# A change to a kernel

A Trainium2 kernel in raw Bass. Each change is traced through the code before it is run; then its result is given, and at the end why.

## The inputs

From the reference program:

~~~python
D_MODEL = 1024
BATCH = 1
SEQ = 256
DEPTH = 2
HEAD_DIM = 64
N_HEADS_A = D_MODEL // (2 * HEAD_DIM)
N_HEADS_B = D_MODEL // (2 * HEAD_DIM)
N_HEADS_C = D_MODEL // (2 * HEAD_DIM)
A_WIDTH = N_HEADS_A * HEAD_DIM
B_WIDTH = N_HEADS_B * HEAD_DIM
HYB_IN = 3 * A_WIDTH + 3 * B_WIDTH + N_HEADS_B
DIFF_QK = 2 * N_HEADS_C * HEAD_DIM
DIFF_V = N_HEADS_C * 2 * HEAD_DIM
D_FF = 2816
CONV_WIDTH = 3
ROPE_THETA = 10000.0
DILATED_PATTERNS = ((128, 1), (512, 4), (2048, 16))
BLOCK_Q = 128
NORM_EPS = 1e-6
SUBLN_EPS = 1e-5
N_EVEN = (DEPTH + 1) // 2
N_ODD = DEPTH // 2
GRID_W = 64
CTX_LEN = 256
N_EVEN_2 = (DEPTH + 1) // 2
N_ODD_2 = DEPTH // 2
BLK = 128
A_HEADS = 4
A_DIM = 128
A_WIDTH_2 = A_HEADS * A_DIM
A_CHUNK = 64
B_HEADS = 8
B_KV = 2
B_WIN = 128
C_HEADS = 8
C_KV = 2
D_HEADS = 8
NA_ROWS = 8
NA_COLS = 16
MIX_WIDTH = A_WIDTH_2 + B_HEADS * HEAD_DIM
EPS = 1e-6
NEG = -1e30
EVEN_COLS = sum(EVEN_SPLITS)
ODD_COLS = sum(ODD_SPLITS)
f32 = jnp.float32
def setup_inputs(seed=0):
    out = dict(first_inputs(seed))
    for name, value in second_inputs(seed + 1).items():
        if name != "x":
            out[name + "_2"] = value
    return out
def setup_inputs(seed=0):
    import zlib
    import numpy as np
    out = dict(_drawn_inputs(seed))
    spreads = {}
    factors = {'final_norm': 2.917,
     'diff_subln': 4.789,
     'ffn_conv_b': 7.195,
     'norm_g_2': 8.0,
     'ffn_conv_b_2': 8.0,
     'mlstm_head_g_2': 22.856,
     'swa_qk_g_2': 8.0,
     'swa_sink_2': 8.0,
     'gqa_qk_g_2': 8.0,
     'na_qk_g_2': 8.0,
     'na_rpb_2': 21.46}
    for name, (base, spread) in spreads.items():
        noise = np.random.default_rng([zlib.crc32(name.encode()), seed]).standard_normal(out[name].shape)
        drawn = base * np.exp(spread * noise) if base else spread * noise
        out[name] = jnp.asarray(drawn.astype(out[name].dtype))
    for name, factor in factors.items():
        out[name] = (out[name] * factor).astype(out[name].dtype)
    return out
~~~

## The kernel

This version passes the check below. Parts that the changes do not touch are left out, as marked.

~~~python
import math
from contextlib import ExitStack
import numpy as np
import concourse.bass as bass
from concourse import mybir
ALU = mybir.AluOpType
ACT = mybir.ActivationFunctionType
F32 = mybir.dt.float32
F32R = mybir.dt.float32r
AX_X = mybir.AxisListType.X
P = 128
D = 1024
# ... lines 13 to 29 left out
WIDTHS = dict(ident=128, negflip=128, dilated=512, causal=256, window=1024, nbhood=512, later=128, earlier=128,
# ... lines 31 to 37 left out
def constants():
    c = {k: np.zeros((P, w), np.float32) for k, w in WIDTHS.items()}
    c["ident"][:] = np.eye(P)
# ... lines 41 to 43 left out
    count = ((delta >= 0) & (delta <= 128)).astype(int) + ((delta >= 0) & (delta % 4 == 0)) + ((delta >= 0) & (delta % 16 == 0))
    dil = np.where(count > 0, -np.log(np.maximum(count, 1)), BIG_NEG).astype(np.float32)
# ... lines 46 to 73 left out
        self.name, self.eng, self.sem, self.noted, self.n = name, eng, sem, noted, 0
# ... lines 75 to 81 left out
def program(nc, io, out, known, noted, debug=None):
    with ExitStack() as ctx:
# ... lines 84 to 132 left out
        psum = [ctx.enter_context(nc.psum_tensor(f"bank{i}", [P, 512], F32)) for i in range(8)]
        def sem(name):
            return ctx.enter_context(nc.semaphore(name))
        tensor_done, vector_done, scalar_done, gpsimd_done = sem("tensor_done"), sem("vector_done"), sem("scalar_done"), sem("gpsimd_done")
# ... lines 137 to 146 left out
        SEM = {"T": tensor_done, "V": vector_done, "A": scalar_done, "G": gpsimd_done}
        def done(*step):
            return known.get(step, 0)
# ... lines 150 to 152 left out
        ident = const("ident")
# ... lines 154 to 159 left out
        def pick(n, row, rows=slice(0, P)):
            return const("ident", row, row + 1, rows).to_broadcast([n, P])
# ... lines 162 to 232 left out
        add_up("1.0 ffn up", io["ffn_w_up"][0], io["ada_w_2"][0])
        add_down_halves("1.0 ffn down", io["ffn_w_down"][0], [ADA_N - 2, ADA_N - 1])
        add_proj("1.1 in", io["diff_w_qkv"][0], QKV_CUTS)
        add_out("1.1 out", io["diff_w_out"][0])
        add_up("1.1 ffn up", io["ffn_w_up"][1], io["ada_w_2"][1])
        add_down_halves("1.1 ffn down", io["ffn_w_down"][1], [2 * ADA_N - 2, 2 * ADA_N - 1])
        add_proj("2.0 in", io["even_w_in_2"][0], EVEN_CUTS)
        add_proj("2.0 out", io["w_out_2"][0], OUT_CUTS)
        add_up("2.0 ffn up", io["ffn_up_2"][0])
        add_down_halves("2.0 ffn down", io["ffn_down_2"][0])
        add_proj("2.1 in", io["odd_w_in_2"][0], ODD_CUTS)
        add_out("2.1 out", io["w_out_2"][1])
        add_up("2.1 ffn up", io["ffn_up_2"][1])
        add_down_halves("2.1 ffn down", io["ffn_down_2"][1])
# ... lines 247 to 255 left out
            i.then_inc(tensor_done, T.one(("T", "half", m)))
# ... lines 257 to 266 left out
                    A.eng.wait_ge(tensor_done, done("T", "half", m - HIGHS))
# ... lines 268 to 273 left out
                                    ALU.subtract).then_inc(gpsimd_done, G.one(("G", "low", m)))
        def product(T, out_, left, right, first, last):
            (lh, ll), (rh, rl) = left, right
            T.eng.matmul(out_, lh, rh, start=first, stop=False)
            T.eng.matmul(out_, ll, rh, start=False, stop=False)
            return T.eng.matmul(out_, lh, rl, start=False, stop=last)
        def fence(E, phase):
            for o in "TVA":
                if o != E.name:
                    E.eng.wait_ge(SEM[o], done(o, "end", phase))
        XN = [work[:, 0:1024], work[:, 1024:2048], work[:, 2048:3072], work[:, 3072:4096]]
        def squares_A(A, ph, parts):
            for step, bank, t, a, b in parts:
                A.eng.wait_ge(SEM[step[0]], done(*step))
                for c in range(a, b, 512):
                    A.eng.activation(psum[bank][:, 0:512], xt[:, t, c:c + 512], ACT.Square, scale=D ** -0.5,
                                     accum_out=stat[:, 2 * t + c // 512:2 * t + c // 512 + 1]).then_inc(scalar_done, A.one(("A", ph, "squares", step[3])))
                    A.eng.wait_ge(scalar_done, A.n)
        def rstd_V(V, ph, tiles):
            t0, n = tiles[0], len(tiles)
            s2 = stat[:, 2 * t0:2 * t0 + 2 * n].rearrange("p (t h) -> p t h", h=2)
            V.eng.wait_ge(vector_done, V.n)
            V.eng.scalar_tensor_tensor(out=stat[:, 16:16 + n], in0=s2[:, :, 0], scalar=EPS, in1=s2[:, :, 1], op0=ALU.add, op1=ALU.add).then_inc(vector_done, V.one())
            V.eng.wait_ge(vector_done, V.n)
            V.eng.reciprocal(stat[:, 16:16 + n], stat[:, 16:16 + n]).then_inc(vector_done, V.one(("V", ph, "inverse")))
            V.eng.wait_ge(scalar_done, done("A", ph, "rstd"))
        def rstd_A(A, ph, tiles):
            n = len(tiles)
            A.eng.wait_ge(vector_done, done("V", ph, "inverse"))
            A.eng.activation(stat[:, 24:24 + n], stat[:, 16:16 + n], ACT.Sqrt).then_inc(scalar_done, A.one(("A", ph, "rstd")))
        def norm_A(A, ph, tiles):
            rstd_A(A, ph, tiles)
            A.eng.wait_ge(scalar_done, A.n)
            for j in range(1, len(tiles), 2):
                A.eng.activation(XN[j], xt[:, tiles[j], :], ACT.Copy, scale=stat[:, 24 + j:25 + j]).then_inc(scalar_done, A.one(("A", ph, "xn", j)))
        def norm_V(V, ph, tiles):
            rstd_V(V, ph, tiles)
            for j in range(0, len(tiles), 2):
                V.eng.tensor_scalar(XN[j], xt[:, tiles[j], :], stat[:, 24 + j:25 + j], None, ALU.mult).then_inc(vector_done, V.one(("V", ph, "xn", j)))
        def norm_T(T, ph, tiles):
            for j in range(len(tiles)):
                e = "VA"[j % 2]
                T.eng.wait_ge(SEM[e], done(e, ph, "xn", j))
                for k in range(KT):
                    i = T.eng.transpose(psum[k][:, j * P:(j + 1) * P], XN[j][:, k * P:(k + 1) * P], ident)
                    if j == len(tiles) - 1:
                        i.then_inc(tensor_done, T.one(("T", ph, "k", k)))
# ... lines 321 to 326 stand in the diff
            for e, step in free:
                T.eng.wait_ge(SEM[e], done(*step))
            for j, t in enumerate(LAT):
                T.eng.wait_ge(vector_done, done("V", x_ph, "x", 2 * half + j))
                for k in range(4 * half, 4 * half + 4):
                    i = T.eng.transpose(turned_k(k)[:, j * P:(j + 1) * P], xt[:, t, k * P:(k + 1) * P], ident)
            i.then_inc(tensor_done, T.one(("T", ph, "turned", half)))
# ... lines 334 to 343 stand in the diff
            V.eng.tensor_scalar(stat[:, 16:18], s2[:, :, 0], EPS, None, ALU.add).then_inc(vector_done, V.one(("V", ph, "first")))
            V.eng.wait_ge(scalar_done, done("A", ph, "root"))
            V.eng.reciprocal(stat[:, 24:26], stat[:, 24:26]).then_inc(vector_done, V.one(("V", ph, "inverse")))
            V.eng.wait_ge(tensor_done, done("T", ph, "rstd"))
            V.eng.tensor_copy(spread[:, 0:SEQ], psum[SPREAD][:, 0:SEQ]).then_inc(vector_done, V.one())
            V.eng.wait_ge(vector_done, V.n)
            for k in range(KT + 1):
                if k < KT:
                    a, b = which(k, 1)
                    V.eng.scalar_tensor_tensor(out=turned_k(k), in0=turned_k(k), scalar=a, in1=spread[:, 0:SEQ],
                                               op0=ALU.mult, op1=ALU.mult).then_inc(vector_done, V.one(("V", ph, "features", k)))
                if k >= 1:
                    q = k - 1
                    a, b = which(q, 1)
                    V.eng.wait_ge(scalar_done, done("A", ph, "high", q))
                    high = nTh[:, q, span(LAT)].bitcast(F32)
                    if b is None:
                        V.eng.tensor_tensor(nTl[:, q, span(LAT)], turned_k(q), high, ALU.subtract).then_inc(vector_done, V.one(("V", ph, "low", q)))
                    else:
                        V.eng.scalar_tensor_tensor(out=nTl[:, q, span(LAT)], in0=turned_k(q), scalar=b, in1=high,
                                                   op0=ALU.add, op1=ALU.subtract).then_inc(vector_done, V.one(("V", ph, "low", q)))
        def front_A(A, ph, x_ph, which, next_ph):
            A.eng.wait_ge(vector_done, done("V", ph, "first"))
            A.eng.wait_ge(scalar_done, done("A", x_ph, "squares", 3))
            for j, t in enumerate(LAT):
                A.eng.activation(stat[:, 24 + j:25 + j], stat[:, 2 * t + 1:2 * t + 2], ACT.Sqrt, bias=stat[:, 16 + j:17 + j]).then_inc(scalar_done, A.one(("A", ph, "root")))
            if x_ph == "setup":
                ahead(A, first_half[next_ph] + 1)
            for k in range(KT):
                a, b = which(k, 1)
                A.eng.wait_ge(vector_done, done("V", ph, "features", k))
                if b is None:
                    A.eng.activation(nTh[:, k, span(LAT)], turned_k(k), ACT.Copy).then_inc(scalar_done, A.one(("A", ph, "high", k)))
                else:
                    A.eng.activation(nTh[:, k, span(LAT)], turned_k(k), ACT.Identity, bias=b).then_inc(scalar_done, A.one(("A", ph, "high", k)))
                if x_ph == "setup" and k in (1, 3, 5):
                    ahead(A, first_half[next_ph] + 2 + k // 2)
                if x_ph != "setup" and k % 4 == 3:
                    ahead(A, first_half[next_ph] + HIGHS - 1 + k // 4)
        def norm_evac_V(V, ph, tiles, which):
            n = len(tiles) * P
            for k in range(KT + 1):
                if k < KT:
                    V.eng.wait_ge(tensor_done, done("T", ph, "k", k))
                    for s in sorted({t // 2 for t in tiles}):
                        lo = [j for j, t in enumerate(tiles) if t // 2 == s][0] * P
                        dst, src = TMP[k % 2][:, lo:lo + SEQ], psum[k][:, lo:lo + SEQ]
# ... lines 391 to 405 left out
                A.eng.activation(nTh[:, k, span(tiles)], TMP[k % 2][:, 0:len(tiles) * P], ACT.Copy).then_inc(scalar_done, A.one(("A", ph, "high", k)))
# ... lines 407 to 412 left out
        def proj_T(T, ph, cuts, pieces, banks, between, normed=None, gates=None):
            for c, (a, b) in enumerate(cuts):
                mine = [p for p in pieces if p["c"] == c]
                for h4 in range(4):
                    wh, wl, m = take_half(T)
                    half, q = h4 // 2, h4 % 2
                    for p in mine:
                        bank = p["n"] % banks
# ... lines 421 to 423 left out
                        elif h4 == 0 and bank == 4 and gates is not None:
                            T.eng.wait_ge(scalar_done, done("A", gates, "gates"))
                        elif h4 == 0 and normed is not None:
                            T.eng.wait_ge(vector_done, done("V", normed, "features", bank))
                        for kk in range(2):
# ... lines 429 to 432 left out
                            i = product(T, psum[bank][:, 0:b - a], (nTh[:, k, tok], nTl[:, k, tok]), (wh[:, kk, :], wl[:, kk, :]), k == 0, k == KT - 1)
# ... lines 434 to 438 left out
                            i.then_inc(tensor_done, T.one(("T", ph, "piece", p["n"])))
# ... lines 440 to 449 left out
                    E.eng.wait_ge(tensor_done, done("T", ph, "piece", p["n"]))
# ... lines 451 to 457 left out
                        E.eng.activation(to, view(src), func).then_inc(E.sem, E.one(("A", ph, "piece", p["n"])))
# ... lines 459 to 464 left out
        def residual_V(V, ph, parts, gated, first=0, end=None):
            for n, (step, bank, t, a, b) in list(enumerate(parts))[first:end]:
                V.eng.wait_ge(tensor_done, done(*step))
                src = psum[bank][:, 0:b - a]
# ... lines 469 to 536 left out
        def turn_T(T, ph, groups, g, banks, needs):
# ... lines 538 to 543 left out
            for j, s in enumerate(srcs):
                i = T.eng.transpose(psum[banks[g % len(banks)]][:, j * P:(j + 1) * P], s, ident)
            i.then_inc(tensor_done, T.one(("T", ph, "turn", g)))
        def turns_T(T, ph, groups, banks=tuple(range(8)), needs=()):
# ... lines 548 to 554 left out
                E.eng.wait_ge(tensor_done, done("T", ph, "turn", g))
# ... lines 556 to 565 left out
                    E.eng.activation(dst, src, ACT.Copy, scale=scale).then_inc(E.sem, E.one(("A", ph, "turn", g)))
# ... lines 567 to 569 left out
        def att_T(T, ph, jobs):
            n = len(jobs)
            for s in range(n + OUT):
                if s < n:
# ... lines 574 to 577 left out
                    bank = psum[s % 3]
                    for (a, b, terms) in j["scores"]:
                        for m, (l, r) in enumerate(terms):
                            i = T.eng.matmul(bank[:, a:b], l, r, start=(m == 0), stop=(m == len(terms) - 1))
                    i.then_inc(tensor_done, T.one(("T", ph, "scores", s)))
                if 0 <= s - TURN < n:
# ... lines 584 to 587 left out
                    for c in range(jobs[q]["n"] // P):
                        i = T.eng.transpose(psum[3 + q % 2][:, c * P:(c + 1) * P], PB[q % NB][:, c * P:(c + 1) * P], ident)
                    i.then_inc(tensor_done, T.one(("T", ph, "turn", q)))
# ... lines 591 to 604 left out
                    i.then_inc(tensor_done, T.one(("T", ph, "out", q)))
# ... lines 606 to 612 left out
                    V.eng.wait_ge(tensor_done, done("T", ph, "scores", s))
                    mn = mxs[:, s % NB:s % NB + 1]
                    if s >= NB:
                        V.eng.wait_ge(tensor_done, done("T", ph, "turn", s - NB))
# ... lines 617 to 649 left out
        def att_A(A, ph, jobs, aside={}):
            n = len(jobs)
            for s in range(n + CLOSE):
# ... lines 653 to 668 left out
                    A.eng.wait_ge(tensor_done, done("T", ph, "turn", q))
                    if q >= NB:
                        A.eng.wait_ge(tensor_done, done("T", ph, "out", q - NB))
                    m = jobs[q]["n"]
                    A.eng.activation(PTB[q % NB][:, 0:m], psum[3 + q % 2][:, 0:m], ACT.Copy).then_inc(scalar_done, A.one(("A", ph, "turned", q)))
                if 0 <= s - CLOSE < n and jobs[s - CLOSE]["close"] is not None:
                    q = s - CLOSE
                    src_cols, dst, _ = jobs[q]["close"]
                    A.eng.wait_ge(tensor_done, done("T", ph, "out", q))
# ... lines 678 to 691 left out
        def in_banks(pieces, banks):
            held = {}
            for p in pieces:
                p["bank"] = banks[p["n"] % len(banks)]
                p["held"] = held.get(p["bank"])
                held[p["bank"]] = p
            return pieces
        def in_T(T, ph, cuts, pieces, normed, between={}):
            for c, (a, b) in enumerate(cuts):
                mine = [p for p in pieces if p["c"] == c]
                for h4 in range(parts(cuts[c])):
                    wh, wl, m = take_half(T)
                    for p in mine:
                        bank = p["bank"]
# ... lines 706 to 708 left out
                        elif h4 == 0:
                            T.eng.wait_ge(vector_done, done("V", normed, "features", bank))
                        each = KT // parts(cuts[c])
                        for kk in range(each):
# ... lines 713 to 716 left out
                            i = product(T, psum[bank][:, 0:b - a], (nTh[:, k, tok], nTl[:, k, tok]), (wh[:, kk, :], wl[:, kk, :]), k == 0, k == KT - 1)
# ... lines 718 to 722 left out
                            i.then_inc(tensor_done, T.one(("T", ph, "piece", p["n"])))
# ... lines 724 to 726 left out
        def in_read(E, ph, cuts, pieces, dst, direct, after):
            taken = first_half[ph] + HIGHS
            for c in range(len(cuts)):
                mine = [p for p in pieces if p["c"] == c]
                for h4 in range(parts(cuts[c])):
                    whole = h4 == parts(cuts[c]) - 1
                    taken += 1
                    for p in mine:
                        bank = psum[p["bank"]]
                        if whole and c in direct:
                            direct[c](E, ph, p, bank)
                        elif whole and p["reader"] == E.name:
                            E.eng.wait_ge(tensor_done, done("T", ph, "piece", p["n"]))
                            to, view, func = dst(c, p["t"], p["a"], p["b"])
                            if E.name == "V":
                                E.eng.tensor_copy(to, view(bank[:, 0:p["b"] - p["a"]])).then_inc(vector_done, E.one(("V", ph, "piece", p["n"])))
                            else:
                                E.eng.activation(to, view(bank[:, 0:p["b"] - p["a"]]), func).then_inc(scalar_done, E.one(("A", ph, "piece", p["n"])))
# ... lines 745 to 750 left out
        def out_T(T, ph, tiles, banks, free, left, ready, gates=None, early=None):
# ... lines 752 to 774 left out
                                i.then_inc(tensor_done, T.one(("T", ph, "piece", n)))
# ... lines 776 to 783 left out
                                V.eng.wait_ge(tensor_done, done("T", ph, "piece", n))
# ... lines 785 to 792 left out
        def out_A(A, ph, tiles, banks, gates=None):
            for r in range(2):
                if r == 1 and gates is not None:
                    gates(A)
                for c in range(2):
                    for q in range(2):
                        for j, t in enumerate(tiles):
                            n = len(tiles) * c + j
                            last = j == len(tiles) - 1
                            if r == 1 and q == 1:
                                if n == 0:
                                    A.eng.activation(stat[:, 32:33], const("ident", 0, 1), ACT.Sqrt).then_inc(scalar_done, A.one())
                                A.eng.wait_ge(vector_done, done("V", ph, "x", n))
                                A.eng.activation(psum[banks[n]][:, :], xt[:, t, c * 512:c * 512 + 512], ACT.Square, scale=D ** -0.5,
                                                 accum_out=stat[:, 2 * t + c:2 * t + c + 1]).then_inc(scalar_done, A.one(("A", ph, "squares", n)))
# ... lines 808 to 810 left out
        SCORES, TURNED, SUMMED = (4, 5), 6, 7
# ... lines 812 to 820 left out
        def pair_T(T, ph, steps, way):
# ... lines 822 to 826 left out
            def turn(q, heads):
# ... lines 828 to 830 left out
                for x in heads:
                    for c in range(n // P):
                        at = (x * n if len(heads) == 2 else 0) + c * P
                        i = T.eng.transpose(psum[TURNED][:, at:at + P], way["probs"](buffer(way, q, x), n)[:, c * P:(c + 1) * P], ident)
                i.then_inc(tensor_done, T.one(("T", ph, "turn", q, heads[-1])))
                turned[0] = ("A", ph, "turned", q, heads[-1])
            for s in range(len(steps) + RP):
                if way["wide"] and is_pair(steps, s - RT):
                    turn(s - RT, (0, 1) if steps[s - RT]["n"] <= 256 else (0,))
                if is_side(steps, s):
# ... lines 841 to 844 left out
                    for x, src in enumerate(j["side"]):
                        i = T.eng.transpose(psum[TURNED][:, x * P:(x + 1) * P], src, ident)
                    i.then_inc(tensor_done, T.one(("T", ph, "side", s)))
                    turned[0] = ("V", ph, "side", s) if j["low"] is not None else ("A", ph, "side", s)
                elif is_pair(steps, s):
# ... lines 850 to 859 left out
                    for (a, b, terms), (_, _, others) in zip(j["heads"][0]["scores"], j["heads"][1]["scores"]):
# ... lines 861 to 864 left out
                                    i.then_inc(tensor_done, T.one(("T", ph, "scores", s, x)))
# ... lines 866 to 892 left out
                    i.then_inc(tensor_done, T.one(("T", ph, "out", q)))
                    T.note(("T", ph, "sum", j["group"]))
                yield
        def pair_V(V, ph, steps, way, aside={}):
            RT, RP = way["RT"], way["RP"]
            for s in range(len(steps) + RP):
                if is_pair(steps, s):
                    j = steps[s]
                    if is_pair(steps, s - RT - 1):
                        V.eng.wait_ge(tensor_done, done("T", ph, "turn", s - RT - 1, 1))
                    for x, head in enumerate(j["heads"]):
                        b = buffer(way, s, x)
                        mn = mxs[:, b:b + 1]
                        bank = psum[SCORES[x]][:, 0:j["n"]]
                        V.eng.wait_ge(tensor_done, done("T", ph, "scores", s, x))
                        if j["mask"] is not None:
                            V.eng.tensor_tensor_reduce(out=way["probs"](b, j["n"]), in0=bank, in1=j["mask"],
                                                       scale=1.0, scalar=(3e38 if head["sink"] is None else head["sink"]), op0=ALU.add, op1=ALU.min,
                                                       accum_out=mn).then_inc(vector_done, V.one(("V", ph, "read", s, x)))
                        else:
                            V.eng.tensor_reduce(mn, bank, AX_X, ALU.min).then_inc(vector_done, V.one())
# ... lines 914 to 950 left out
        def pair_A(A, ph, steps, way, aside={}):
# ... lines 952 to 954 left out
                A.eng.wait_ge(tensor_done, done("T", ph, "turn", q, heads[-1]))
                if steps[q]["tile"] is not None:
                    A.eng.wait_ge(tensor_done, done("T", ph, "sum", steps[q]["group"] - 2))
                    to = way["both"](steps[q]["group"])[heads[0]].rearrange("p (c t q) -> p c t q", t=2, q=P)[:, :, steps[q]["tile"], :]
# ... lines 959 to 961 left out
                    A.eng.wait_ge(tensor_done, done("T", ph, "out", q - 2))
                to = way["turned"](q)[:, heads[0] * n:(heads[-1] + 1) * n]
                A.eng.activation(to, psum[TURNED][:, 0:len(heads) * n], ACT.Copy).then_inc(scalar_done, A.one(("A", ph, "turned", q, heads[-1])))
            for s in range(len(steps) + RP):
# ... lines 966 to 970 left out
                        A.eng.wait_ge(tensor_done, done("T", ph, "turn", s - RT - 1, 1))
# ... lines 972 to 983 left out
                    A.eng.wait_ge(tensor_done, done("T", ph, "side", s))
# ... lines 985 to 994 left out
                if is_pair(steps, s - RP) and steps[s - RP]["close"] is not None:
                    q = s - RP
                    cols, dst, _ = steps[q]["close"]
                    A.eng.wait_ge(tensor_done, done("T", ph, "out", q))
                    A.eng.activation(dst, psum[SUMMED][:, cols], ACT.Copy).then_inc(scalar_done, A.one())
                    if steps[q]["squares"] is not None:
                        A.eng.activation(steps[q]["squares"], psum[SUMMED][:, cols], ACT.Square, scale=P ** -0.5).then_inc(scalar_done, A.one())
                    A.note(("A", ph, "group", steps[q]["group"]))
                yield
        def head_pairs(jobs):
            out_ = []
            for e, o in zip(jobs[0::2], jobs[1::2]):
                out_.append(dict(n=e["n"], mask=e["mask"], heads=[dict(scores=j["scores"], sink=j["sink"], factor=j["factor"], v=j["v"], out=j["out"][1:]) for j in (e, o)],
                                 open=e["open"], group=e["group"], close=o["close"], squares=o["squares"], needs=(), value_needs=(), tile=None))
# ... lines 1009 to 1016 left out
        def jobs_of_pairs(heads, tiles, tile0, scores, n, mask, sink_of, values, dst):
            jobs = []
            group = 0
            for pair in range(heads // 2):
                for ti, t in enumerate(tiles):
                    for par in range(2):
                        h = 2 * pair + par
                        lastj = ti == len(tiles) - 1 and par == 1
                        jobs.append(dict(
                            n=n(t), scores=scores(h, t), mask=mask(t), sink=sink_of(h), factor=None, v=values(h, t),
                            out=(None, slice(64 * par, 64 * par + 64), slice(ti * P, (ti + 1) * P), True, True, False),
                            open=(ti == 0 and par == 0), group=group, needs=(), value_needs=(), squares=None,
# ... lines 1029 to 1031 left out
        WITH_ADA = ("1.0 ffn up", "1.1 ffn up")
        def up_bank(ph, f, u, n):
            return psum[f % 4][:, u * n:(u + 1) * n] if ph in WITH_ADA else psum[2 * (f % 4) + u][:, 0:n]
        def up_T(T, ph, lo, n, ada, normed):
            tile = 0
            T.eng.wait_ge(vector_done, done("V", normed, "features", 0))
            for f in range(FC):
# ... lines 1039 to 1055 left out
                for _ in range(ADA_AFTER[f] if ada else 0):
# ... lines 1057 to 1073 left out
                A.eng.wait_ge(tensor_done, done("T", ph, "up", f))
# ... lines 1075 to 1126 left out
        DOWN_BANKS = {"1.0 ffn down": (7, 4, 0, 1), "1.1 ffn down": (7, 4, 0, 1), "2.0 ffn down": (4, 5, 6, 7, 0, 1, 2, 3), "2.1 ffn down": (0, 1, 6, 7)}
        def down_T(T, ph, up, tiles, middle=None, early=None):
# ... lines 1129 to 1157 left out
        def ahead_and_squares(A, ph, parts, steps, count):
            A.eng.wait_ge(scalar_done, A.n)
            A.eng.activation(stat[:, 32:33], const("ident", 0, 1), ACT.Sqrt).then_inc(scalar_done, A.one())
            per = len(parts) * steps // count
            for c in range(count // steps):
                ahead(A, first_half[ph] + steps * (c + 1) + HIGHS - (2 if c + 1 == count // steps else 0))
                squares_A(A, ph, [(("V", ph, "x", n), bank, t, a, b) for n, (_, bank, t, a, b) in enumerate(parts)][c * per:(c + 1) * per])
# ... lines 1165 to 1174 left out
            i.then_inc(tensor_done, T.one(("T", "ada", n)))
# ... lines 1176 to 1180 left out
                V.eng.wait_ge(tensor_done, done("T", ph, "rows", g))
# ... lines 1182 to 1187 left out
        def ada_cols_T(T, ph, layer):
            T.eng.wait_ge(vector_done, done("V", WITH_ADA[layer], "rows", 2))
            for pair in (((0, 1), (0, 1)), ((4, 3), (3, 2))):
                for k4 in range(4):
                    for half in range(2):
                        for idx, w in zip(*pair):
# ... lines 1194 to 1198 left out
                            i = T.eng.matmul(psum[4 + j][:, 2 * n:2 * n + 2], mod[r, at:at + P],
                                             const("ident", 32 * j + 2 * layer, 32 * j + 2 * layer + 2, r), start=True, stop=True, tile_position=(32 * j, 0))
            i.then_inc(tensor_done, T.one(("T", ph, "cols")))
        def ada_cols_V(V, ph, layer):
            V.eng.wait_ge(tensor_done, done("T", ph, "cols"))
# ... lines 1204 to 1216 left out
        def gates_T(T, ph, idx, streams, layer, bank=4):
            n = 0
            for s in streams:
                for half in range(2):
                    g, j = idx // 2, (idx % 2) * 2 + half
                    r = slice(32 * j, 32 * j + 4)
                    i = T.eng.matmul(psum[bank + 2 * streams.index(s) + half][:, :], pick(4, 32 * j + 2 * layer + s, r), mod[r, g * 512:(g + 1) * 512],
                                     start=True, stop=True, tile_position=(32 * j, 0))
                    n += 1
            i.then_inc(tensor_done, T.one(("T", ph, "gates")))
        def gates_A(A, ph, streams, up=None, bank=4):
            if up is not None:
                A.eng.wait_ge(vector_done, done("V", up, "low", FC - 1))
            A.eng.wait_ge(tensor_done, done("T", ph, "gates"))
            for s in streams:
                for half in range(2):
                    A.eng.wait_ge(scalar_done, A.n)
                    A.eng.activation(gate[:, s * D + half * 512:s * D + half * 512 + 512], psum[bank + 2 * streams.index(s) + half][:, :], ACT.Copy).then_inc(scalar_done, A.one(("A", ph, "gates")))
# ... lines 1235 to 1265 left out
        def jobs_l1(half):
            jobs = []
            for t in range(2):
                for h in range(4 * half, 4 * half + 4):
                    for m in range(2):
# ... lines 1271 to 1273 left out
                        jobs.append(dict(
# ... lines 1275 to 1279 left out
                            squares=qkt[:, 4096 + 512 * (2 * half + t):4608 + 512 * (2 * half + t)] if last else None,
# ... lines 1281 to 1358 left out
        def mgate_rows_T(T, ph):
# ... lines 1360 to 1362 left out
            for g in range(4):
                for t in ALL:
                    i = T.eng.matmul(psum[7][32 * g:32 * g + MH, t * P:(t + 1) * P], row3(t, 2048 + 4 * g, 2052 + 4 * g), ident, start=True, stop=True)
            i.then_inc(tensor_done, T.one(("T", ph, "gates")))
        def mgate_cols_T(T, ph):
            T.eng.wait_ge(vector_done, done("V", ph, "rows"))
            n = 0
            for d in range(2):
                for what in range(2):
                    for t in ALL:
                        i = T.eng.matmul(psum[7][:, 4 * n:4 * n + 4], mrow(d, what)[:, t * P:(t + 1) * P],
                                         const("ident", 0, MH, slice(0, MH)), start=True, stop=True)
                        n += 1
            i.then_inc(tensor_done, T.one(("T", ph, "cols")))
# ... lines 1377 to 1390 left out
            V.eng.wait_ge(tensor_done, done("T", ph, "gates"))
# ... lines 1392 to 1423 left out
            V.eng.wait_ge(tensor_done, done("T", ph, "cols"))
# ... lines 1425 to 1445 left out
                    i.then_inc(tensor_done, T.one(("T", ph, "spread", 2 * h + d)))
# ... lines 1447 to 1454 left out
                    i.then_inc(tensor_done, T.one(("T", ph, "qk", n)))
# ... lines 1456 to 1467 left out
                    i.then_inc(tensor_done, T.one(("T", ph, "sum", g)))
# ... lines 1469 to 1473 left out
                        A.eng.wait_ge(tensor_done, done("T", ph, "spread", 2 * h + d))
# ... lines 1475 to 1488 left out
                    V.eng.wait_ge(tensor_done, done("T", ph, "spread", 2 * h + d))
# ... lines 1490 to 1496 left out
                V.eng.wait_ge(tensor_done, done("T", ph, "sum", g))
# ... lines 1498 to 1525 left out
                    V.eng.wait_ge(tensor_done, done("T", ph, "qk", n))
                    if h >= 1 and s == 0:
                        V.eng.wait_ge(tensor_done, done("T", ph, "sum", 2 * h - 1))
# ... lines 1529 to 1532 left out
                    V.note(("V", ph, "pt", n))
                if h + 1 < MH:
                    mask(h + 1)
                for d in range(2):
                    finish(2 * h + d)
        def mout_G(G, ph):
            G.eng.wait_ge(vector_done, done("V", "end", "2.0 mlstm"))
            G.eng.wait_ge(scalar_done, done("A", "end", "2.0 mlstm"))
            sq = work[:, 4096:4608]
            for t in ALL:
                h = row3(t, 0, 512)
                if t:
                    G.eng.wait_ge(vector_done, done("V", ph, "sum", t - 1))
                G.eng.tensor_tensor(sq, h, h, ALU.mult).then_inc(gpsimd_done, G.one(("G", ph, "squares", t)))
                G.eng.wait_ge(gpsimd_done, G.n)
                G.eng.tensor_tensor(h, h, head_g[:, :], ALU.mult).then_inc(gpsimd_done, G.one())
                G.eng.wait_ge(gpsimd_done, G.n)
                G.eng.tensor_tensor(h, h, row3(t, 1536, 2048), ALU.mult).then_inc(gpsimd_done, G.one(("G", ph, "gated", t)))
            G.eng.wait_ge(scalar_done, done("A", ph, "rstd"))
            for t in ALL:
                h = row3(t, 0, 512)
                G.eng.wait_ge(gpsimd_done, done("G", ph, "gated", t))
                G.eng.tensor_tensor(hv(h, MD), hv(h, MD), over(rms[:, t * MH:(t + 1) * MH], MH, MD), ALU.mult).then_inc(gpsimd_done, G.one(("G", ph, "out", t)))
        def mout_sum_V(V, ph, t):
            V.eng.wait_ge(gpsimd_done, done("G", ph, "squares", t))
            V.eng.tensor_reduce(rms[:, t * MH:(t + 1) * MH], hv(work[:, 4096:4608], MD), AX_X, ALU.add).then_inc(vector_done, V.one(("V", ph, "sum", t)))
        def mout_inverse_V(V, ph):
            at = TT * MH
            V.eng.wait_ge(vector_done, V.n)
            V.eng.tensor_scalar(rms[:, 0:at], rms[:, 0:at], 1.0 / MD, EPS, ALU.mult, ALU.add).then_inc(vector_done, V.one())
            V.eng.wait_ge(vector_done, V.n)
            V.eng.reciprocal(rms[:, 0:at], rms[:, 0:at]).then_inc(vector_done, V.one(("V", ph, "inverse")))
        def turns_mout():
            return [([row3(t, h * P, (h + 1) * P) for t in ALL], (nTh[:, h, :], nTl[:, h, :])) for h in range(MH)]
        def lay(kind, layer, k):
            base = {"attn": 0, "ffn": 16}[kind] + layer * 8 + k
            return veccol[:, base:base + 1]
        def tap1(layer):
            c = lambda j, f: convcol[:, layer * 88 + j * 22 + f:layer * 88 + j * 22 + f + 1]
            return c
        def tap2(layer):
            def c(u, j, f):
                o = (2 + 2 * layer) * 88 + 44 * j + 22 * u + f
                return convcol[:, o:o + 1]
            return c
        phases = []
        def phase(name, T=None, V=None, A=None, no_fence=""):
            phases.append((name, {"T": T, "V": V, "A": A}, no_fence))
# ... lines 1581 to 1592 stand in the diff
            V.eng.memset(lam[:, 6:7], EPS).then_inc(vector_done, V.one(("V", "setup", "eps")))
            V.eng.memset(lam[:, 7:8], SUB_EPS).then_inc(vector_done, V.one())
            V.eng.memset(silu_below[:, :, 0:2], 0.0).then_inc(vector_done, V.one())
            V.eng.wait_ge(tensor_done, done("T", "setup", "gains"))
            V.eng.tensor_copy(veccol[:, 0:16], psum[0][:, 0:16]).then_inc(vector_done, V.one(("V", "setup", "gains")))
        def first_A(A):
            A.eng.wait_ge(vector_done, done("V", "setup", "eps"))
            A.eng.activation(stat[:, 32:33], lam[:, 6:7], ACT.Sqrt).then_inc(scalar_done, A.one())
            A.eng.wait_ge(x_in, 16 * 2)
            for t in LAT:
                for half in range(2):
                    A.eng.wait_ge(scalar_done, A.n)
                    A.eng.activation(psum[2][:, :], xt[:, t, half * 512:half * 512 + 512], ACT.Square, scale=D ** -0.5,
                                     accum_out=stat[:, 2 * t + half:2 * t + half + 1]).then_inc(scalar_done, A.one(("A", "setup", "squares", 2 * half + t - 2)))
        def setup_T(T):
            T.eng.wait_ge(loaded, 16 * N_LOADS)
            T.eng.transpose(psum[5][:, 0:80], vrows, const("ident", 0, 80, slice(0, 80)))
            for i in range(4):
                T.eng.transpose(psum[6][:, i * 88:(i + 1) * 88], crow[i], const("ident", 0, 88, slice(0, 88)))
            for i in range(4, 6):
                m = T.eng.transpose(psum[4][:, (i - 4) * 88:(i - 3) * 88], crow[i], const("ident", 0, 88, slice(0, 88)))
            m.then_inc(tensor_done, T.one(("T", "setup", "cols")))
        def setup_V(V):
            V.eng.wait_ge(loaded, 16 * N_LOADS)
            V.eng.tensor_scalar(nsink[:, :], sink[:, :], -1.0, None, ALU.mult).then_inc(vector_done, V.one())
            V.eng.tensor_scalar(sub_g[:, 0:1], sub_g[:, 0:1], 1.0 - LAM_INIT, None, ALU.mult).then_inc(vector_done, V.one())
            l4 = lam_in.rearrange("p (a b e) -> p a b e", a=2, b=2)
            pr = work[:, 2048:2176].rearrange("p (a e) -> p a e", a=2)
            V.eng.tensor_tensor(pr, l4[:, :, 0, :], l4[:, :, 1, :], ALU.mult).then_inc(vector_done, V.one())
            V.eng.wait_ge(vector_done, V.n)
            V.eng.tensor_reduce(lam[:, 0:2], pr, AX_X, ALU.add).then_inc(vector_done, V.one(("V", "setup", "dots")))
            V.eng.wait_ge(tensor_done, done("T", "setup", "cols"))
            V.eng.tensor_copy(veccol[:, 16:80], psum[5][:, 16:80]).then_inc(vector_done, V.one(("V", "setup", "vec")))
            V.eng.tensor_copy(convcol[:, 0:352], psum[6][:, 0:352]).then_inc(vector_done, V.one())
            V.eng.tensor_copy(convcol[:, 352:528], psum[4][:, 0:176]).then_inc(vector_done, V.one(("V", "setup", "cols")))
        def setup_lambda_V(V):
            V.eng.wait_ge(scalar_done, done("A", "setup", "exps"))
            V.eng.tensor_tensor(lam[:, 5:6], lam[:, 3:4], lam[:, 2:3], ALU.subtract).then_inc(vector_done, V.one())
            V.eng.wait_ge(vector_done, V.n)
            V.eng.tensor_scalar(lam[:, 4:5], lam[:, 5:6], LAM_INIT, None, ALU.subtract).then_inc(vector_done, V.one())
        def setup_A(A):
            A.eng.wait_ge(vector_done, done("V", "setup", "cols"))
            A.eng.activation(lam[:, 2:4], lam[:, 0:2], ACT.Exp).then_inc(scalar_done, A.one(("A", "setup", "exps")))
            A.eng.activation(st2[:, 64:80].rearrange("p (k s) -> p s k", s=2),
                                    veccol[:, 64:80].rearrange("p (s k) -> p s k", s=2), ACT.Silu).then_inc(scalar_done, A.one())
            A.eng.wait_ge(scalar_done, A.n)
            A.eng.activation(silu_below[:, :, 2:4], silu_c, ACT.Copy).then_inc(scalar_done, A.one())
            A.eng.wait_ge(ctx_in, 16)
# ... lines 1641 to 1652 left out
        phase("setup", first_T, first_V, first_A)
# ... lines 1654 to 1674 left out
            return [(("T", ph, "out", half), DOWN_BANKS[ph][k * half + j], t, 512 * half, 512 * half + 512) for half in range(2) for j, t in enumerate(tiles)]
        def ffn_phases(ph, norm, tiles, layer, block, gate_idx, mixed=None, following=None):
            n = len(tiles) * P
            lo = 512 - n
            up, down = ph + " up", ph + " down"
            nm, _, which = norm
# ... lines 1681 to 1689 left out
            if block == 1:
# ... lines 1691 to 1694 left out
                early = None if following is None else lambda T: turn_x_T(T, following, down, 0, [("V", ("V", down, "cols"))])
                phase(down, lambda T: down_T(T, down, up, tiles, lambda T: (T.eng.wait_ge(scalar_done, done("A", down, "squares", 1)), ada_cols_T(T, down, layer)), early),
                      lambda V: (ada_rows_V(V, up, layer, (2,)), residual_V(V, down, down_parts(down, tiles), False, 0, 2), ada_cols_V(V, down, layer),
                                 gained_V(V) if layer == 1 else None, residual_V(V, down, down_parts(down, tiles), False, 2)),
                      lambda A: ahead_and_squares(A, down, down_parts(down, tiles), FC // 2, FC), no_fence="T")
# ... lines 1700 to 1704 left out
            def gates_then_down_T(T):
                if len(streams) == 1:
                    T.eng.wait_ge(vector_done, done("V", up, "low", FC - 3))
                    gates_T(T, down, gate_idx, streams, layer)
                down_T(T, down, up, tiles)
            phase(down, gates_then_down_T, lambda V: (V.eng.wait_ge(scalar_done, done("A", down, "gates")),
                                                      residual_V(V, down, down_parts(down, tiles), True)),
                  lambda A: (gates_A(A, down, streams, up, 4 if len(streams) == 1 else 0), ahead_and_squares(A, down, down_parts(down, tiles), FC // 2, FC)), no_fence="T")
# ... lines 1713 to 1718 left out
                A.eng.wait_ge(tensor_done, done("T", ph, "turn", g))
# ... lines 1720 to 1725 left out
        def rope_1(stride):
            def piece_V(E, ph, p, bank):
# ... lines 1728 to 1730 left out
                E.eng.wait_ge(tensor_done, done("T", ph, "piece", p["n"]))
                r = rotated_V(E, bank[:, :], 8, (const("cos1", j * DH, (j + 1) * DH), const("sin1", j * DH, (j + 1) * DH)), False)
                E.eng.tensor_tensor(big[:, j * stride + p["a"]:j * stride + p["b"]], bank[:, :], r, ALU.add).then_inc(vector_done, E.one(("V", ph, "piece", p["n"])))
            return piece_V
        def fox_T(T):
            for e, step in both_read("1.0 in", 0):
                T.eng.wait_ge(SEM[e], done(*step))
            for j in range(2):
                T.eng.matmul(psum[7][0:64 + NH, j * P:(j + 1) * P], big[:, j * S1 + 3008:j * S1 + 3080], ident, start=True, stop=True)
                i = T.eng.matmul(psum[7][0:NH, j * P:(j + 1) * P], big[:, j * S1 + 3072:j * S1 + 3080], ident, start=True, stop=True)
            i.then_inc(tensor_done, T.one(("T", "fox", "rows")))
        def fox_V(V):
            f, t1, c, t2 = (frow[:, i * SEQ:(i + 1) * SEQ] for i in range(4))
            V.eng.wait_ge(tensor_done, done("T", "fox", "rows"))
# ... lines 1745 to 1757 left out
        def ahead_step(ph, count):
            return lambda A: ahead(A, first_half[ph] + count)
        both_read = lambda ph, n: [("V", ("V", ph, "piece", n)), ("A", ("A", ph, "piece", n + 1))]
        IN_BANKS = (0, 1, 2, 3)
        def woven(ph, norm, cuts, dst, direct, jobs, out_needs, plan, between={}, after_V={}, after_A={}, aside_V={}, aside_A={},
# ... lines 1763 to 1768 left out
            def freed(n):
                o = [p for p in pieces if p["bank"] == n][-1]
# ... lines 1771 to 1819 left out
        woven("1.0", ("1.0 norm", LAT, lambda k, s: (lay("attn", 0, k), None)), HYB_CUTS, plain(2, S1), {c: rope_1(S1) for c in (1, 2)},
              l0_sides((0, 1)) + ja + l0_sides((2, 3)) + jb, lambda k: ("V", "1.0", "group", k),
              [(20, 0), (8, 18), (16, 24), (8, 15), (8, 24), (8, 0)],
              between={(1, 1, 1): [setup_T], (1, 2, 1): [fox_T]}, after_V={0: [setup_V], 1: [fox_V], 2: [setup_lambda_V]}, after_A={1: [fox_A], 2: [setup_A]}, mixed="setup", following="1.0 norm2")
        ffn_phases("1.0 ffn", ("1.0 norm2", LAT, lambda k, s: (lay("ffn", 0, k), None)), LAT, 0, 1, None, "1.0 out", "1.1 norm")
# ... lines 1825 to 1855 left out
        woven("1.1", ("1.1 norm", LAT, lambda k, s: (lay("attn", 1, k), None)), QKV_CUTS, plain(2, S2), {c: rope_1(S2) for c in (0, 1, 3, 4)},
# ... lines 1857 to 1862 left out
              mixed="1.0 ffn down", following="1.1 norm2")
        ffn_phases("1.1 ffn", ("1.1 norm2", LAT, lambda k, s: (lay("ffn", 1, k), None)), LAT, 1, 1, None, "1.1 out")
# ... lines 1865 to 1906 left out
        def heads_in(key, at, n, squares, free, shape, finish, copy=None):
            def piece(E, ph, p, bank):
                x, j = bank[:, 0:n * DH], p["j"]
                if E.name == "A":
                    E.eng.wait_ge(tensor_done, done("T", ph, "piece", p["n"]))
                    for e, step in free:
                        E.eng.wait_ge(SEM[e], done(*step))
                    E.eng.activation(squares(j), x, ACT.Square, scale=DH ** -0.5).then_inc(scalar_done, E.one())
                    if copy is not None:
                        to, a, b = copy(p["t"])
                        E.eng.activation(to, bank[:, a:b], ACT.Copy).then_inc(scalar_done, E.one())
                    E.note(("A", key, "squares", j))
                else:
                    E.eng.wait_ge(scalar_done, done("A", key, "squares", j))
                    E.eng.tensor_reduce(rms[:, at + n * j:at + n * j + n], hv(squares(j), DH), AX_X, ALU.add).then_inc(vector_done, E.one(("V", key, "means")))
                    shape(E, x, p)
            def roots(pieces):
# ... lines 1924 to 1927 left out
                def scale_V(V, ph):
# ... lines 1929 to 1931 left out
                    for p in pieces:
                        by = over(rms[:, at + n * p["j"]:at + n * p["j"] + n], n, DH)
                        for to in finish(p["t"]):
                            V.eng.tensor_tensor(to, hv(psum[p["bank"]][:, 0:n * DH], DH), by, ALU.mult).then_inc(vector_done, V.one())
# ... lines 1936 to 1988 left out
        ffn_phases("2.0 ffn", ("2.0 norm2", ALL, shift_scale(0, 1)), ALL, 0, 2, 5)
# ... lines 1990 to 2023 left out
            A.eng.wait_ge(tensor_done, done("T", "2.1 in", "piece", odd_pieces[-1]["n"]))
# ... lines 2025 to 2053 left out
        ffn_phases("2.1 ffn", ("2.1 norm2", LAT, shift_scale(1, 1)), LAT, 1, 2, 5, "2.1 out")
# ... lines 2055 to 2094 left out
        def _(sp):
# ... lines 2096 to 2123 left out
        def _(act):
            act.dma_start(ident, io["const"][:, 0:P]).then_inc(ident_in, 16)
# ... lines 2126 to 2128 left out
        def _(pool):
# ... lines 2130 to 2135 left out
        def _(pe):
# ... lines 2137 to 2139 left out
        def _(dve):
# ... lines 2141 to 2146 left out
def kernel(**inputs):
# ... lines 2148 to 2150 left out
    for _ in range(2):
# ... lines 2152 to 2164 left out
~~~

## The check

Each version is built for the chip and then run in the instruction-level simulator with its race detector on. The run must end, and the outputs must be finite and agree with the reference within bounds. A version can fail by a data race, a semaphore race, a deadlock, NaN or inf, wrong values, a read of memory that it has not written, or a refusal by the build. The simulator fills memory that was never written with NaN and refuses most reads of bytes that still belong to an earlier tile.

## Change 1, to the kernel above

~~~diff
--- before.py
+++ after.py
@@ -321,6 +321,9 @@
         TMP = [gate[:, 1024:1536], gate[:, 1536:2048]]
         def span(tiles):
             return slice(tiles[0] * P, (tiles[-1] + 1) * P)
+        def warm_T(T, bank, count):
+            for _ in range(count):
+                T.eng.matmul(psum[bank][:, 0:P], ident, ident, start=True, stop=True)
         SPREAD = 3
         turned_k = lambda k: psum[4 + k % 4][:, k // 4 * SEQ:k // 4 * SEQ + SEQ]
         def turn_x_T(T, ph, x_ph, half, free=()):
@@ -334,10 +337,12 @@
         def front_T(T, ph, x_ph):
             if x_ph != "setup":
                 turn_x_T(T, ph, x_ph, 1)
+            warm_T(T, SPREAD, 2 if x_ph == "setup" else 5)
             T.eng.wait_ge(vector_done, done("V", ph, "inverse"))
             for j in range(2):
                 i = T.eng.matmul(psum[SPREAD][:, j * P:(j + 1) * P], stat[:, 24 + j:25 + j].to_broadcast([P, P]), ident, start=True, stop=True)
             i.then_inc(tensor_done, T.one(("T", ph, "rstd")))
+            warm_T(T, 0, 8)
         def front_V(V, ph, x_ph, which):
             s2 = stat[:, 4:8].rearrange("p (t h) -> p t h", h=2)
             V.eng.wait_ge(scalar_done, done("A", x_ph, "squares", 1))
@@ -1581,12 +1586,14 @@
         vrows, crow = work[0:80, 0:P], [work[0:88, P * (1 + i):P * (2 + i)] for i in range(6)]
         def first_T(T):
             T.eng.wait_ge(ident_in, 16)
+            warm_T(T, 1, 5)
             T.eng.wait_ge(x_in, 16 * 2)
             for half in range(2):
                 for j, t in enumerate(LAT):
                     for k in range(4 * half, 4 * half + 4):
                         i = T.eng.transpose(turned_k(k)[:, j * P:(j + 1) * P], xt[:, t, k * P:(k + 1) * P], ident)
             i.then_inc(tensor_done, T.one(("T", "1.0 norm", "turned")))
+            warm_T(T, 1, 6)
             T.eng.wait_ge(first_in, 16)
             T.eng.transpose(psum[0][:, 0:16], vrows[0:16, :], const("ident", 0, 16, slice(0, 16))).then_inc(tensor_done, T.one(("T", "setup", "gains")))
         def first_V(V):
~~~

### Trace

1. The hunks in order.
   - Hunk 1 defines `warm_T`: `count` matmuls of `ident` by `ident` into columns 0:128 of `psum[bank]`, with no wait and no increment.
   - Hunk 2, `front_T`: 2 or 5 warm matmuls into bank `SPREAD` = 3 before the wait on "inverse", and 8 into bank 0 after "rstd".
   - Hunk 3, `first_T`: 5 into bank 1 after `ident_in`, and 6 more into bank 1 after the "turned" increment.

2. Operand legality. `ident` already serves as the moving operand of the rstd matmul, beside an fp32 broadcast of `stat`. The new call has K = M = N = 128, and 128 fp32 columns are 512 bytes of one 2 KiB bank. Both operands start at partition 0 and lie in SBUF. `act.dma_start(ident, ...)` fills them, and T waits `ident_in` at 16 first. The operands are legal and initialised.

3. Does a missing increment shift any count? `T.one` is not called, so `T.n` and every noted step keep their values. The waits on "turned" and "rstd" sit on instructions issued before the trailing warm matmuls. No semaphore value moves.

4. Bank 1 in setup. During `first_A` the squares write `psum[2]`. T transposes into banks 4 to 7, then into bank 0 for the gains. `setup_T` later uses 5, 6 and 4. No printed setup access by V or A names bank 1. The next projection into it is T's own, and the Trainium skill's TensorE page says matmuls start and complete in program order. Bank 1 is clean.

5. Bank 0 after "rstd". In setup, V copies the gains from `psum[0]`, and the copy increments before V's later "inverse". T waits for "inverse", so the read has ended. After "1.0 ffn down", bank 0 holds piece n = 2. A's square of n = 2 precedes squares 3; root waits squares 3, inverse waits root, and T waits inverse. V then reads bank 3 and turned banks 4 to 7, never bank 0. The later projection has its own "piece" increment behind the warm matmuls. This placement closes.

6. Bank 3 before "inverse", setup case: two matmuls. No printed setup reader or writer of bank 3 exists. In "1.0 ffn down", `DOWN_BANKS` is (7, 4, 0, 1), so squares 0 to 3 go to 7, 4, 0, 1. Five warm matmuls in bank 3 meet none of them. The gate-up banks `f % 4` were evacuated before the residual could finish, since down consumes their results.

7. Bank 3 before "inverse", with x_ph = "1.0 out" or "1.1 out". `turn_x_T(..., 1)` waits `done("V", x_ph, "x", 2 + j)`, thus x 2 and x 3. T then transposes and issues five matmuls to bank 3. In `out_A`, A waits x n and runs `activation(psum[banks[n]][:, :], ..., ACT.Square ...)`. For n = 3 both engines are released by the same V event, x 3. What are `banks`? The call is left out, so the exact tuple is unproved.

8. The printed lines narrow step 7. Attention holds `SCORES` 4 and 5, `TURNED` 6 and `SUMMED` 7. `IN_BANKS` is (0, 1, 2, 3), and `freed(n)` looks up the last input piece of bank n, the sort of step `out_T` could take as `free`. `out_T` has four pieces (two tiles by two column halves). Its `left` and `ready` parameters suggest that it overlaps remaining attention, which would leave banks 0 to 3 for it. The early half turn also covers all of 4 to 7 while later pieces may remain. The likely four banks therefore include 3.

9. If piece p uses bank 3, can A's square of p overlap the warm matmuls? In the natural order p = 3. T's path after x 3 is eight short transposes, including those for tile 2; A's path is a 512-column activation, possibly behind the square of piece 2. Nothing in `front_T` waits on A before the warm matmuls. The old first write to bank 3 came after inverse, which followed root and A's wait on squares 3. The new write falls outside that chain. The Trainium skill's PSUM page says a TensorE write against a ScalarE write on the same bank and quadrant collides. The square's result is scratch, but the unordered write remains.

10. Weighing. Banks 0 and 1 close, as does bank 3 after setup and after the ffn down. The riskiest new access is bank 3 in the norms after the out phases, where the chain that protected `SPREAD` now starts too late. It depends on the left-out bank tuple, which the surrounding allocation points to being 0 to 3. The forecast is a PSUM race between T's warm matmul and A's squares.

Verdict before the run: it fails with a data race (chance of passing: 36 in 100).

### Result

The version failed with a data race.

~~~text
PsumBankConflict: PSUM bank conflict (core 0): PE WRITE(bank3) and the earlier Activation WRITE(bank3) both use PSUM bank 3, partitions 0-31, and nothing orders them: the earlier instruction is Activation instruction #137 and engine PE is only synchronized with Activation instructions through #129.
Prior Instruction I-960 : ACT Activation wait:S[vector_done]>=150 out=[dt.float32@bank3_set:[[512, 128], [1, 512]], dt.float32@stat_78_set+7:[[64, 128], [1, 1]]] in=[dt.float32@x_tokens_52_set+3584:[[4096, 128], [1, 512]], 0, 0.03125, 0] func=ActivationFunctionType.Square  update:S[scalar_done]++1
Current Instruction I-5581 :  PE Matmult out=[dt.float32@bank3_set:[[512, 128], [1, 128]]] in=[dt.float32@con_63_set:[[3328, 128], [1, 128]], dt.float32@con_63_set:[[3328, 128], [1, 128]]] start_tensor_calc=True stop_tensor_calc=True tile_size=(128, 128) tile_position=(0, 0) 
~~~

## Trying a fix

Steps 7 to 9 found it: `stat` +7 and token offset 3584 identify tile 3, second half, hence A's square n = 3 (#137) in bank 3, while PE has synchronised only through #129. T must wait for "squares" 3, which also keeps the warm matmuls before "inverse".

~~~diff
--- before.py
+++ after.py
@@ -338,4 +338,5 @@
             if x_ph != "setup":
                 turn_x_T(T, ph, x_ph, 1)
+                T.eng.wait_ge(scalar_done, done("A", x_ph, "squares", 3))
             warm_T(T, SPREAD, 2 if x_ph == "setup" else 5)
             T.eng.wait_ge(vector_done, done("V", ph, "inverse"))
~~~

A's program order puts every earlier square before "squares" 3, so the warm writes to bank 3 follow them all, after both out phases. No deadlock should appear: T's next wait, "inverse", already implies this one through "root". No count moves. The remaining risk is another conflict in a later phase hidden by this stop, chiefly around bank 0 after "rstd"; steps 4 to 6 close the printed cases, so a pass is likely. Chance of passing: 88 in 100.

The patched version passed the check.

The patch cures the fault: the run confirms that waiting for squares 3 orders bank 3; it was not run on a chip. It gives up the overlap of the five warm matmuls with the remaining squares. After "1.0 ffn down", whose squares miss bank 3, that order is not needed. "steps 4 to 6 close the printed cases" is false of bank 0: only step 5 treats it, omitting the out phases, where "inverse" orders A's squares. "after both out phases" leaves one out: the call of `ffn_phases` for "2.1 ffn" passes "2.1 out" where the earlier calls pass "1.0 out" and "1.1 out". The lines that use this argument are left out, but the new wait stands in `front_T` for every `x_ph` except "setup", so it holds there too, whatever the bank tuple.

## Why change 1 failed

Before the change, the first write to `SPREAD` came after T's wait on "inverse". V reaches "inverse" after "root", and A reaches "root" after squares 3.

The deciding rule is in the message, and the Trainium skill's PSUM page agrees: a TensorE write and a ScalarE write on one bank and quadrant at once raise `PSUM_COLLISION`, status 1004. On a chip, a run in which they overlap would end with that status (not run).

The trace in hindsight. The forecast before the change was run was right. Steps 7 and 9 decided it. Step 3 is false in "The waits on "turned" and "rstd" sit on instructions issued before": the increments sit there. Step 9 is false in "T's path after x 3 is eight short transposes, including those for tile 2": tile 2's four need only x 2, and four for tile 3 follow the wait on x 3. Step 7 is incomplete: it names "1.0 out" and "1.1 out" and misses "2.1 out". Step 8 inferred the left-out bank tuple; the message confirms bank 3 for n = 3. The patched version keeps the setup bank 1 matmuls of `first_T`, which step 4 closed.

To carry over. When filler matmuls are placed ahead of an existing wait, check whether that wait was what ordered their bank after another engine's last access, scratch outputs of Square included.
